# A change to a kernel

A Trainium2 kernel in Tile for eight cores. Each change is traced through the code before it is run; then its result is given, and at the end why.

## The inputs

From the reference program:

~~~python
D_MODEL = 1024
BATCH = 1
SEQ = 1024
DEPTH = 2
N_A_LAYERS = DEPTH // 2
N_B_LAYERS = DEPTH - N_A_LAYERS
HEAD_DIM = 64
MIX_WIDTH = D_MODEL
MEM_HEADS = 4
MEM_WIDTH = MEM_HEADS * HEAD_DIM
N_MEM = 256
LRU_WIDTH = MIX_WIDTH - MEM_WIDTH
LRU_BLOCKS = 6
LRU_BLOCK = LRU_WIDTH // LRU_BLOCKS
CONV_WIDTH = 4
LRU_C = 8.0
SWA_Q_HEADS = (MIX_WIDTH - MEM_WIDTH) // HEAD_DIM
SWA_KV_HEADS = 4
SWA_GROUP = SWA_Q_HEADS // SWA_KV_HEADS
KV_WIDTH = SWA_KV_HEADS * HEAD_DIM
WINDOW = 128
BLOCK = 128
ROPE_DIM = HEAD_DIM // 4
ROPE_THETA = 500000.0
D_FF = -(-8 * D_MODEL // (3 * 256)) * 256
A_IN_WIDTH = 2 * LRU_WIDTH + MEM_WIDTH
B_IN_WIDTH = SWA_Q_HEADS * HEAD_DIM + MEM_WIDTH
EPS = 1e-6
NEG_INF = -1e30
kernel_name = "hybrid_rglru_swa_sink_yoco"
_drawn_inputs = setup_float32
def setup_float32(seed: int = 0) -> dict:
    key = jax.random.key(0)
    ks = jax.random.split(key, 24)
    def nrm(k, shape, scale):
        return jax.random.normal(k, shape, dtype=jnp.float32) * scale
    def gain(k, shape):
        return 1.0 + 0.05 * jax.random.normal(k, shape, dtype=jnp.float32)
    u = jax.random.uniform(ks[14], (N_A_LAYERS, LRU_WIDTH), dtype=jnp.float32,
                           minval=0.81, maxval=0.998)
    a0 = jnp.sqrt(u)
    lru_lambda = jnp.log(a0) - jnp.log1p(-a0)
    return {
        "x": nrm(ks[0], (BATCH, SEQ, D_MODEL), 1.0),
        "mem": nrm(ks[1], (BATCH, N_MEM, D_MODEL), 1.0),
        "norm_mix_pre": gain(ks[2], (DEPTH, D_MODEL)),
        "norm_mix_post": gain(ks[3], (DEPTH, D_MODEL)),
        "norm_ffn_pre": gain(ks[4], (DEPTH, D_MODEL)),
        "norm_ffn_post": gain(ks[5], (DEPTH, D_MODEL)),
        "mem_norm": gain(ks[6], (D_MODEL,)),
        "w_mem_kv": nrm(ks[7], (DEPTH, D_MODEL, 2 * MEM_WIDTH), D_MODEL ** -0.5),
        "w_in_a": nrm(ks[8], (N_A_LAYERS, D_MODEL, A_IN_WIDTH), D_MODEL ** -0.5),
        "conv_w": nrm(ks[9], (N_A_LAYERS, CONV_WIDTH, LRU_WIDTH), CONV_WIDTH ** -0.5),
        "conv_b": nrm(ks[10], (N_A_LAYERS, LRU_WIDTH), 0.02),
        "w_gate_r": nrm(ks[11], (N_A_LAYERS, LRU_BLOCKS, LRU_BLOCK, LRU_BLOCK), LRU_BLOCK ** -0.5),
        "b_gate_r": nrm(ks[12], (N_A_LAYERS, LRU_WIDTH), 0.02),
        "w_gate_i": nrm(ks[13], (N_A_LAYERS, LRU_BLOCKS, LRU_BLOCK, LRU_BLOCK), LRU_BLOCK ** -0.5),
        "b_gate_i": nrm(ks[15], (N_A_LAYERS, LRU_WIDTH), 0.02),
        "lru_lambda": lru_lambda,
        "norm_kv": gain(ks[16], (D_MODEL,)),
        "w_kv_shared": nrm(ks[17], (D_MODEL, 2 * KV_WIDTH), D_MODEL ** -0.5),
        "w_in_b": nrm(ks[18], (N_B_LAYERS, D_MODEL, B_IN_WIDTH), D_MODEL ** -0.5),
        "sinks": nrm(ks[19], (N_B_LAYERS, SWA_Q_HEADS), 1.0),
        "w_out": nrm(ks[20], (DEPTH, MIX_WIDTH, D_MODEL), MIX_WIDTH ** -0.5),
        "w_ffn_in": nrm(ks[21], (DEPTH, D_MODEL, 2 * D_FF), D_MODEL ** -0.5),
        "w_ffn_out": nrm(ks[22], (DEPTH, D_FF, D_MODEL), D_FF ** -0.5),
    }
def setup_float32(seed=0):
    import zlib
    import numpy as np
    out = dict(_drawn_inputs(seed))
    spreads = {}
    factors = {'mem_norm': 2.816, 'b_gate_r': 8.0, 'b_gate_i': 7.689, 'sinks': 18.023, 'norm_kv': 7.444}
    for name, (base, spread) in spreads.items():
        noise = np.random.default_rng([zlib.crc32(name.encode()), seed]).standard_normal(out[name].shape)
        drawn = base * np.exp(spread * noise) if base else spread * noise
        out[name] = __import__('jax').numpy.asarray(drawn.astype(out[name].dtype))
    for name, factor in factors.items():
        out[name] = (out[name] * factor).astype(out[name].dtype)
    return out
def setup_inputs():
    return {k: jnp.asarray(v).astype(jnp.bfloat16) for k, v in setup_float32(0).items()}
~~~

## The kernel

This version passes the check below.

~~~python
from contextlib import ExitStack
import numpy as np
import ml_dtypes
from concourse import bass, mybir
from concourse.libnrt import PhysicalAddress
from concourse.replica_groups import get_dma_mask_from_physical, logical_to_physical_core_id
BF = mybir.dt.bfloat16
F32 = mybir.dt.float32
ALU = mybir.AluOpType
ACTF = mybir.ActivationFunctionType
AX = mybir.AxisListType
POOL = mybir.EngineType.Pool
G8 = [list(range(8))]
EPS = 1e-6
D = 1024
FF = 2816
FH = FF // 2
GROUPS = [(0, 4), (4, 4), (8, 3)]
def input_shard_spec():
    return {}
def _consts():
    bf = ml_dtypes.bfloat16
    ident = np.eye(128, dtype=np.float32).astype(bf)
    per = np.zeros((8, 128, 80), np.float32)
    for r in range(8):
        p, h = r // 2, r % 2
        for b in range(3):
            for s in range(8):
                on = 1.0 if (s % 2 == h and s < 2 * p) else 0.0
                i = b * 8 + s
                if s == 0:
                    per[r, :, i] = 0.0
                    per[r, :, 24 + i] = 0.0
                else:
                    per[r, :, i] = on
                    per[r, :, 24 + i] = 1.0 - on
                per[r, :, 48 + i] = on
        per[r, :, 72] = 0.5 if p == 0 else 0.0
        per[r, :, 73] = 1.0 if p > 0 else 0.0
        per[r, :, 74] = 1.0 - h
        per[r, :, 75] = float(h)
    q = np.arange(128)[:, None]
    c = np.arange(256)[None, :]
    rel = q + 128 - c
    ok = (rel >= 0) & (rel < 128)
    mask = np.zeros((8, 128, 256), np.float32)
    for r in range(8):
        o = ok & ((r > 0) | (c >= 128))
        mask[r] = np.where(o, 0.0, -1e30)
    inv = 1.0 / (500000.0 ** (np.arange(0, 16, 2, dtype=np.float32) / np.float32(16)))
    ang = np.arange(1024, dtype=np.float32)[:, None] * inv[None, :].astype(np.float32)
    cs, sn = np.cos(ang), np.sin(ang)
    rope = np.concatenate([cs, cs, sn, sn], axis=1).astype(np.float32)
    return ident, per, mask.astype(bf), rope
def kernel(tc, ins, outs):
    nc = tc.nc
    ident_np, per_np, mask_np, rope_np = _consts()
    c_ident = nc.inline_tensor(ident_np, name="c_ident")
    c_per = nc.inline_tensor(per_np, name="c_per")
    c_mask = nc.inline_tensor(mask_np, name="c_mask")
    c_rope = nc.inline_tensor(rope_np, name="c_rope")
    pid = nc.sync.partition_id()
    hh = pid % 2
    pp = pid // 2
    es = ExitStack()
    const = es.enter_context(tc.sbuf_pool(name="const", bufs=1))
    wts = es.enter_context(tc.sbuf_pool(name="wts", bufs=1))
    ffw = es.enter_context(tc.sbuf_pool(name="ffw", bufs=1))
    act = es.enter_context(tc.sbuf_pool(name="act", bufs=1))
    rcv = es.enter_context(tc.sbuf_pool(name="rcv", bufs=1))
    psA = es.enter_context(tc.psum_pool(name="psA", bufs=8))
    def bankA(name="bA"):
        return psA.tile([128, 512], F32, name=name, tag="bA")
    def bankAh(name="bAh"):
        return psA.tile([128, 1024], BF, name=name, tag="bA")
    def mm(out, l, r, start, stop, **k):
        return nc.tensor.matmul(out, lhsT=l, rhs=r, start=start, stop=stop, **k)
    SYNC = mybir.DependencyInfo(mybir.DependencyClass.Sync, mybir.DependencyReason.DATA)
    def behind(i, j):
        tc.add_manual_dep(i.ins, j.ins.name, SYNC, reason="pace loads")
    recent = []
    def ld(out, in_, pace=0, after=None):
        i = nc.sync.dma_start(out=out, in_=in_)
        if pace and len(recent) >= pace:
            behind(i, recent[-pace])
        if after is not None:
            behind(i, after)
        recent.append(i)
        return i
    carry_g = rcv.tile([128, 8, 6], F32, name="carry_g")
    rmix = rcv.tile([128, 2, D], BF, name="rmix")
    rhn = [rcv.tile([128, 8, 128], BF, name=f"rhn{l}") for l in range(2)]
    rff = [rcv.tile([128, D], BF, name=f"rff{l}") for l in range(2)]
    rkv = rcv.tile([128, 768], BF, name="rkv")
    rout = rcv.tile([128, 8, D], BF, name="rout")
    rdum = rcv.tile([128, 24], BF, name="rdum")
    mes = ExitStack()
    ma = mes.enter_context(tc.sbuf_pool(name="mixa", bufs=1))
    warm = const.tile([128, 1], F32, name="warm")
    nc.vector.memset(warm[:], 0.0)
    nc.scalar.preload_act_table_set("natural_log_exp_and_others")
    wz = const.tile([128, 512], BF, name="wz")
    nc.vector.memset(wz[:], 0.0)
    x2 = ma.tile([128, 2, D], BF, name="x2", tag="x2")
    xh = act.tile([128, D], BF, name="xh", tag="ho")
    xs = ins["x"][0]
    for t in range(2):
        ld(x2[:, t, :], xs[bass.ds(pp * 256 + t * 128, 128), :])
    ld(xh[0:3, :], xs[bass.ds((pp * 256 + 1021) % 1024, 3), :])
    sc = nc.scalar.dma_start
    ident = const.tile([128, 128], BF, name="ident")
    sc(out=ident[:], in_=c_ident[:, :])
    vA = const.tile([16, 128], BF, name="vA")
    vB = const.tile([56, 128], BF, name="vB")
    vC = const.tile([24, 128], BF, name="vC")
    sc(out=vA[:], in_=ins["norm_mix_pre"].rearrange("l (k p) -> (l k) p", p=128))
    sc(out=vB[0:24, :], in_=ins["conv_w"][0].rearrange("j (b p) -> (j b) p", p=128))
    gq = nc.gpsimd.dma_start
    for i, n in enumerate(["conv_b", "b_gate_r", "b_gate_i", "lru_lambda"]):
        gq(out=vB[24 + 6 * i:30 + 6 * i, :], in_=ins[n][0].rearrange("(b p) -> b p", p=128))
    gq(out=vB[48:56, :], in_=ins["mem_norm"].rearrange("(k p) -> k p", p=128))
    gq(out=vC[0:16, :], in_=ins["norm_ffn_pre"].rearrange("l (k p) -> (l k) p", p=128))
    gq(out=vC[16:24, :], in_=ins["norm_kv"].rearrange("(k p) -> k p", p=128))
    wA = wts.tile([128, 8, 1024], BF, name="wA0", tag="wA")
    wina = ins["w_in_a"][0].rearrange("(k p) c -> p k c", p=128)
    for kh in range(2):
        ld(wA[:, kh * 4:kh * 4 + 4, 0:384], wina[:, kh * 4:kh * 4 + 4, bass.ds(hh * 384, 384)])
    per = const.tile([128, 80], F32, name="per")
    ld(per[:], c_per[bass.ds(pid, 1), :, :].rearrange("o p c -> p (o c)"))
    wg = wts.tile([128, 2, 3, 128], BF, name="wg")
    ld(wg[:, 0], ins["w_gate_r"][0][bass.ds(hh * 3, 3)].rearrange("b i j -> i b j"))
    ld(wg[:, 1], ins["w_gate_i"][0][bass.ds(hh * 3, 3)].rearrange("b i j -> i b j"))
    mem = [act.tile([128, D], BF, name=f"mem{t}", tag="xn", bufs=2) for t in range(2)]
    for t in range(2):
        ld(mem[t][:], ins["mem"][0][t * 128:(t + 1) * 128, :])
    ld(wA[:, :, 384:768], wina[:, :, bass.ds(768 + hh * 384, 384)])
    wmkv = ins["w_mem_kv"]
    wmk0 = wts.tile([128, 8, 2, 128], BF, name="wmk0")
    ld(wmk0[:, :, 0, :], wmkv[0].rearrange("(k p) c -> p k c", p=128)[:, :, bass.ds(hh * 128, 128)])
    ld(wA[:, :, 768:896], wina[:, :, bass.ds(1536 + hh * 128, 128)])
    ld(wmk0[:, :, 1, :], wmkv[0].rearrange("(k p) c -> p k c", p=128)[:, :, bass.ds(256 + hh * 128, 128)])
    wO = wts.tile([128, 8, D], BF, name="wO0", tag="wO")
    ld(wO[:, 0:3, :], ins["w_out"][0][bass.ds(hh * 384, 384), :].rearrange("(k p) c -> p k c", p=128))
    ld(wO[:, 3, :], ins["w_out"][0][bass.ds(768 + hh * 128, 128), :])
    xo = act.tile([128, D], BF, name="xo")
    ld(xo[:], xs[bass.ds(pid * 128, 128), :])
    wM = wts.tile([128, 8, 512], BF, name="wM0", tag="wM")
    ld(wM[:], wmkv[1].rearrange("(k p) c -> p k c", p=128))
    gpost = [None] * 4
    def load_gpost(i, after=None):
        g = const.tile([128, D], BF, name=f"gpost{i}", tag="gpost", bufs=2)
        ld(g[:], ins["norm_mix_post" if i % 2 == 0 else "norm_ffn_post"][i // 2:i // 2 + 1, :].broadcast_to([128, D]),
           pace=2, after=after)
        gpost[i] = g
    def load_win(l, after={}):
        win = ffw.tile([128, 8, 2, FH], BF, name=f"win{l}", tag="win")
        src = ins["w_ffn_in"][l].rearrange("(k p) c -> p k c", p=128)
        i = 0
        for (t0, n) in GROUPS:
            for g in range(2):
                for kh in range(4):
                    ld(win[:, kh * 2:kh * 2 + 2, g, t0 * 128:(t0 + n) * 128],
                       src[:, kh * 2:kh * 2 + 2, bass.ds(g * FF + hh * FH + t0 * 128, n * 128)], pace=3,
                       after=after.get(i))
                    i += 1
        return win
    def load_wout(l, after=None):
        wout = ffw.tile([128, 11, D], BF, name=f"wou{l}", tag="wou")
        srco = ins["w_ffn_out"][l][bass.ds(hh * FH, FH), :].rearrange("(k p) c -> p k c", p=128)
        for a in range(0, 11, 2):
            b = min(a + 2, 11)
            ld(wout[:, a:b, :], srco[:, a:b, :], pace=2, after=after)
        return wout
    identf = const.tile([128, 128], F32, name="identf")
    onesf = const.tile([128, 128], F32, name="onesf")
    nc.gpsimd.memset(onesf[:], 1.0)
    mhalf = const.tile([128, 1], F32, name="mhalf")
    nc.gpsimd.memset(mhalf[:], -0.5)
    nc.gpsimd.tensor_copy(identf[:], ident[:])
    zz = const.tile([128, 256], F32, name="zz")
    nc.gpsimd.memset(zz[:], 0.0)
    diag = const.tile([128, 12, 128], BF, name="diag")
    def columns(v, n, name):
        ps = bankAh()
        nc.tensor.transpose(ps[:, 0:n], v[:], ident[0:n, 0:n])
        o = const.tile([128, n], F32, name=name)
        nc.vector.tensor_copy(o[:], ps[:, 0:n])
        return o
    uid = [0]
    last_junk = [None]
    def sq_sum(src, n=128):
        uid[0] += 1
        ss = act.tile([128, 4], F32, name=f"ss{uid[0]}", tag="ss", bufs=4)
        junk = act.tile([128, D], BF, name=f"jk{uid[0]}", tag="jk", bufs=1)
        o = 0
        for i, s in enumerate(src):
            w = s.shape[-1]
            nc.scalar.activation(junk[0:n, o:o + w], s, ACTF.Square, accum_out=ss[0:n, i:i + 1])
            o += w
        last_junk[0] = junk
        return ss
    def rstd_of(src, n=128):
        ss = sq_sum(src, n)
        r = act.tile([128, 1], F32, name=f"rs{uid[0]}", tag="rs", bufs=8)
        c = ss[0:n, 0:1]
        if len(src) == 3:
            nc.gpsimd.tensor_scalar(c, c, ss[0:n, 1:2], None, op0=ALU.add)
        if len(src) == 1:
            nc.gpsimd.tensor_scalar(c, c, float(D * EPS), None, op0=ALU.add)
        else:
            m = len(src) - 1
            nc.gpsimd.tensor_scalar(c, c, ss[0:n, m:m + 1], float(D * EPS), op0=ALU.add, op1=ALU.add)
        nc.gpsimd.tensor_tensor(r[0:n], ss[0:n, 0:1], mhalf[0:n], op=ALU.pow)
        return r
    def transposed(xn, n=128):
        o = []
        for a, b in ((0, 5), (5, 8)):
            ps = bankAh()
            for k in range(a, b):
                nc.tensor.transpose(ps[:, (k - a) * n:(k - a + 1) * n], xn[0:n, k * 128:(k + 1) * 128], ident[0:n, 0:n])
            o.append(ps[:, 0:(b - a) * n].rearrange("p (k t) -> p k t", k=b - a))
        return o
    def gain_evac(out, ps, g):
        nc.vector.tensor_tensor(out, ps, g.unsqueeze(2).broadcast_to(list(ps.shape)), op=ALU.mult)
    def gain_evac2(out, ps, g, both=False):
        gain_evac(out[:, 0:5, :], ps[0], g[:, 0:5])
        if both:
            gain_evac(out[:, 5:8, :], ps[1], g[:, 5:8])
            return
        for k in range(5, 8):
            nc.scalar.activation(out[:, k, :], ps[1][:, k - 5, :], ACTF.Copy, scale=g[:, k:k + 1])
    def keep_warm(src, n):
        ps = bankA()
        for i in range(n):
            mm(ps[:, 0:src.shape[-1]], wz[:, 0:128], src, True, True)
    HALF = [slice(0, 512), slice(512, 1024)]
    PART = [slice(0, 640), slice(640, 1024)]
    TRI = [slice(0, 512), slice(512, 768), slice(768, 1024)]
    def post(l, halves, base, outs_, parts=HALF):
        r = rstd_of([halves(i) for i in range(len(parts))])
        gm = act.tile([128, D], F32, name=f"gm{l}", tag="pt", bufs=1)
        for i, s in enumerate(parts):
            nc.vector.scalar_tensor_tensor(gm[:, s], halves(i), 32.0, gpost[l][:, s], op0=ALU.mult, op1=ALU.mult)
        def write(o, which=(0, 1)):
            for s in [PART[i] for i in which]:
                nc.vector.scalar_tensor_tensor(o[:, s], gm[:, s], r[:], base[:, s], op0=ALU.mult, op1=ALU.add)
        for o in outs_:
            write(o)
        return write
    def normed2(h):
        r = rstd_of([h[:, s] for s in PART])
        keep_warm(last_junk[0][:, 512:1024], 6)
        uid[0] += 1
        r32 = act.tile([128, 1], F32, name=f"rr{uid[0]}", tag="rs", bufs=8)
        xn = act.tile([128, D], BF, name=f"xn{uid[0]}", tag="xn", bufs=2)
        nc.vector.tensor_scalar(xn[:, 0:640], h[:, 0:640], r[:], 32.0, op0=ALU.mult, op1=ALU.mult)
        nc.gpsimd.tensor_scalar(r32[:], r[:], 32.0, None, op0=ALU.mult)
        nc.scalar.activation(xn[:, 640:1024], h[:, 640:1024], ACTF.Copy, scale=r32[:])
        return xn
    with tc.collective(
        replica_groups=G8,
        shared_outs=[carry_g[:], rmix[:], rhn[0][:], rhn[1][:], rff[0][:], rff[1][:], rkv[:], rout[:], rdum[:]],
        sems=8,
    ) as cc:
        S_CAR, S_MIX, S_HN0, S_HN1, S_FF0, S_FF1, S_KV, S_OUT = cc.sems
        def share_engines(base, target, node, want):
            ph = [logical_to_physical_core_id(base + r, node, trn_type="TRN2") for r in range(8)]
            masks = [get_dma_mask_from_physical(ph[r], ph[target]) for r in range(8)]
            load = [0] * 16
            res = {}
            for r in sorted(range(8), key=lambda r: (bin(masks[r]).count("1"), r)):
                es_ = sorted((e for e in range(16) if masks[r] >> e & 1), key=lambda e: (load[e], e))[:want]
                for e in es_:
                    load[e] += 1
                res[r] = es_
            return res
        def p2p(sem, fn, n=256, eng=16, gather=False):
            for arm in tc.SwitchCoreId([POOL], n=n):
                lg = arm.logical
                rank = lg % 8
                ps = arm.pa.phys
                used = 0
                todo = fn(rank)
                transfers = []
                for (target, src, dst, *want_) in todo:
                    pd = logical_to_physical_core_id(lg - rank + target, arm.node_id_4 & 1, trn_type="TRN2")
                    free = get_dma_mask_from_physical(ps, pd) & ~used
                    want = want_[0] if want_ else eng // len(todo)
                    es_ = [e for e in range(16) if free >> e & 1][:want]
                    if gather:
                        es_ = share_engines(lg - rank, target, arm.node_id_4 & 1, want)[rank]
                    m = sum(1 << e for e in es_)
                    used |= m
                    pa = PhysicalAddress.from_phys(pd)
                    transfers.append(bass.RemoteDMATransfer(
                        dma_engine_mask=m, srcs=[src],
                        dsts=[bass.Dst(dst, rid=pa.rid, pnc=pa.pnc, write_sem=sem.sem)],
                        alu_op=bass.HOSTGEN_ALU_COPY))
                if transfers:
                    cc.remote_dma_fused(transfers)
        def mem_scores(pool, q_of, k_of, nm_):
            ps = [bankA() for b in range(2)]
            for c in range(2):
                for b in range(2):
                    mm(ps[b][:, c * 256:(c + 1) * 256], q_of(b, c), k_of(b, c), True, True)
            return ps
        def mem_soft(pool, ps, nm_, pr):
            nm = pool.tile([128, 4], F32, name=nm_ + "nm")
            for b in range(2):
                nc.vector.tensor_reduce(nm[:, 2 * b:2 * b + 2], ps[b][:].rearrange("p (u m) -> p u m", u=2), axis=AX.X,
                                        op=ALU.max, negate=True)
            sm = pool.tile([128, 4], F32, name=nm_ + "sm")
            for u in range(4):
                nc.scalar.activation(pr[:, u, :], ps[u // 2][:, (u % 2) * 256:(u % 2 + 1) * 256], ACTF.Exp,
                                     bias=nm[:, u:u + 1], accum_out=sm[:, u:u + 1])
            return pr, sm
        def mem_scale(pr, sm):
            nc.vector.reciprocal(sm[:], sm[:])
            for u in range(4):
                nc.vector.tensor_scalar(pr[:, u, :], pr[:, u, :], sm[:, u:u + 1], None, op0=ALU.mult)
        def mem_out(pr, pT, v_of, out_of):
            pt = bankAh()
            for u in range(4):
                for m in range(2):
                    i = u * 2 + m
                    nc.tensor.transpose(pt[:, i * 128:(i + 1) * 128], pr[:, u, m * 128:(m + 1) * 128], ident[:])
            nc.vector.tensor_copy(pT.rearrange("p a b -> p (a b)"), pt[:])
            po = bankA()
            for c in range(2):
                for b in range(2):
                    for m in range(2):
                        mm(po[b * 64:(b + 1) * 64, c * 128:(c + 1) * 128], v_of(b, c, m), pT[:, (b * 2 + c) * 2 + m, :],
                           m == 0, m == 1)
            nc.scalar.copy(out_of, po[:, 0:256])
        def rows_diag(rs, widths, name):
            out = []
            for i, (r, w) in enumerate(zip(rs, widths)):
                dg = ma.tile([128, 128], F32, name=f"{name}d{i}", tag="dg", bufs=3)
                nc.vector.tensor_scalar(dg[0:w, 0:w], identf[0:w, 0:w], r[0:w], 32.0, op0=ALU.mult, op1=ALU.mult)
                out.append(dg)
            return out
        def rows(dgs, widths):
            ps = bankA()
            o = 0
            for dg, w in zip(dgs, widths):
                mm(ps[:, o:o + w], onesf[0:w, :], dg[0:w, 0:w], True, True)
                o += w
            return ps
        man = tc.manual_schedule(engines={mybir.EngineType.PE, mybir.EngineType.DVE, mybir.EngineType.Activation, POOL})
        man.__enter__()
        pack = ffw.tile([128, 11, D], BF, name="pack", tag="wou")[:].rearrange("p a b -> p (a b)")
        hn = pack[:, 0:2080].rearrange("p (k t) -> p k t", k=8)
        xr = ma.tile([128, 3, 260], BF, name="xr")
        xc = ma.tile([128, 3, 256], BF, name="xc")
        memT = pack[:, 2080:4128].rearrange("p (k t) -> p k t", k=8)
        R0 = ma.tile([128, 260], F32, name="R0")
        keep_warm(wz[:], 9)
        rx = [None] * 3
        xt = []
        ssh = act.tile([128, 1], F32, name="ssh")
        jh = act.tile([128, D], F32, name="jh", tag="f")
        rx[0] = act.tile([128, 1], F32, name="rsh")
        nc.vector.scalar_tensor_tensor(jh[0:3, :], xh[0:3, :], 1.0, xh[0:3, :], op0=ALU.mult, op1=ALU.mult, accum_out=ssh[0:3, :])
        for t in range(2):
            rx[1 + t] = rstd_of([x2[:, t, :]])
            xt.append(transposed(x2[:, t, :]))
            if t == 0:
                vecA = columns(vA, 16, "vecA")
                g_mix = [vecA[:, 0:8], vecA[:, 8:16]]
                gain_evac2(hn[:, :, 3:131], xt[0], g_mix[0], both=True)
        nc.gpsimd.tensor_scalar(ssh[0:3, :], ssh[0:3, :], float(D * EPS), None, op0=ALU.add)
        nc.gpsimd.tensor_tensor(rx[0][0:3], ssh[0:3, :], mhalf[0:3], op=ALU.pow)
        hps = bankAh()
        for k in range(8):
            nc.tensor.transpose(hps[:, k * 4:k * 4 + 3], xh[0:3, k * 128:(k + 1) * 128], ident[0:3, 0:3])
        gain_evac2(hn[:, :, 131:259], xt[1], g_mix[0])
        gain_evac(hn[:, :, 0:3], hps[:, 0:32].rearrange("p (k t) -> p k t", k=8)[:, :, 0:3], g_mix[0])
        keep_warm(wz[:], 4)
        vec = columns(vB, 56, "vecB")
        g_mem = vec[:, 48:56]
        v8 = vec[:, 0:48].rearrange("p (g b) -> p g b", g=8)
        sel = const.tile([128, 8, 3], F32, name="sel")
        nc.vector.tensor_scalar(sel[:], v8[:, :, 0:3], per[:, 74:75], None, op0=ALU.mult)
        nc.vector.scalar_tensor_tensor(sel[:], v8[:, :, 3:6], per[:, 75:76], sel[:], op0=ALU.mult, op1=ALU.add)
        cb, b_r, b_i, lam = (sel[:, 4 + i, :] for i in range(4))
        xr_ps = []
        def proj_xr(b):
            ps = bankA()
            for k in range(8):
                mm(ps[:, 0:259], wA[:, k, b * 128:(b + 1) * 128], hn[:, k, 0:259], k == 0, k == 7)
            xr_ps.append(ps)
        def scale_xr(b):
            nc.vector.tensor_tensor(xr[:, b, 0:259], xr_ps[b][:, 0:259], R0[:, 0:259], op=ALU.mult)
        dgx = rows_diag(rx, (3, 128, 128), "R0")
        for b in range(3):
            for j in range(4):
                i = j * 3 + b
                e = nc.gpsimd if (b, j) in ((1, 2), (1, 3), (2, 0), (2, 1), (2, 2), (2, 3)) else nc.vector
                e.tensor_scalar(diag[:, i, :], ident[:], sel[:, j, b:b + 1], None, op0=ALU.mult)
        rm = [None] * 2
        mt = [None] * 2
        proj_xr(0)
        psR = rows(dgx, (3, 128, 128))
        proj_xr(1)
        rm[0] = rstd_of([mem[0][:]])
        l1 = const.tile([128, 3], F32, name="l1")
        nc.scalar.activation(l1[:], lam, ACTF.Abs)
        nc.scalar.activation(l1[:], l1[:], ACTF.Exp, scale=-1.0)
        nc.scalar.activation(l1[:], l1[:], ACTF.Ln, bias=1.0)
        nc.scalar.activation(R0[:, 0:3], psR[:, 0:3], ACTF.Copy, scale=per[:, 73:74])
        nc.scalar.copy(R0[:, 3:259], psR[:, 3:259])
        rm[1] = rstd_of([mem[1][:]])
        nc.gpsimd.memset(rout[:], 0.0)
        nc.scalar.activation(warm[:], warm[:], ACTF.Tanh)
        ls4 = const.tile([128, 3], F32, name="ls4")
        hb = const.tile([128, 6], F32, name="hb")
        nc.vector.tensor_scalar(hb[:].rearrange("p (g b) -> p g b", g=2), sel[:, 5:7, :], 0.5, None, op0=ALU.mult)
        def f32tile(tag, name, **k):
            return act.tile([128, D], F32, name=name, tag=tag, **k)[:, 0:768].rearrange("p (b t) -> p b t", b=3)
        tr = ma.tile([128, 3, 256], BF, name="tr")
        ti = ma.tile([128, 3, 256], BF, name="ti")
        av = f32tile("h", "av", bufs=2)
        uu = f32tile("h", "uu", bufs=2)
        mu = f32tile("pt", "mu")
        hl = f32tile("f", "hl")
        srs = ma.tile([128, 3], F32, name="srs")
        csend = ma.tile([128, 6], F32, name="csend")
        def conv(b):
            ps2 = bankA()
            for j in range(4):
                mm(ps2[:, 0:256], diag[:, j * 3 + b, :], xr[:, b, j:j + 256], j == 0, j == 3)
            nc.vector.tensor_scalar(xc[:, b, :], ps2[:, 0:256], cb[:, b:b + 1], None, op0=ALU.add)
        def gates(b):
            ps = bankA()
            for gi in range(2):
                mm(ps[:, gi * 256:gi * 256 + 256], wg[:, gi, b, :], xc[:, b, :], True, True)
            nc.scalar.activation(tr[:, b, :], ps[:, 0:256], ACTF.Tanh, bias=hb[:, b:b + 1], scale=0.5,
                                 accum_out=srs[:, b:b + 1])
            nc.scalar.activation(av[:, b, :], tr[:, b, :], ACTF.Exp, bias=ls4[:, b:b + 1], scale=ls4[:, b:b + 1])
            nc.scalar.activation(ti[:, b, :], ps[:, 256:512], ACTF.Tanh, bias=hb[:, 3 + b:4 + b], scale=0.5)
        def gate_fin(b):
            m = mu[:, b, :]
            nc.vector.scalar_tensor_tensor(m, av[:, b, :], -1.0, av[:, b, :], op0=ALU.mult, op1=ALU.mult)
            nc.vector.tensor_scalar(m, m, -1.0, 1.0, op0=ALU.max, op1=ALU.add)
            nc.vector.scalar_tensor_tensor(uu[:, b, :], ti[:, b, :], 1.0, xc[:, b, :], op0=ALU.add, op1=ALU.mult)
        nc.vector.tensor_scalar(ls4[:], lam, 0.0, None, op0=ALU.min)
        nc.vector.tensor_tensor(ls4[:], ls4[:], l1[:], op=ALU.subtract)
        nc.vector.tensor_scalar(ls4[:], ls4[:], 4.0, None, op0=ALU.mult)
        gps = []
        gts = []
        gg = ma.tile([128, 3, 256], BF, name="gg")
        yT = ma.tile([128, 4, 256], BF, name="yT")
        def gate_proj(b):
            ps = bankA()
            for k in range(8):
                mm(ps[:, 0:256], wA[:, k, 384 + b * 128:512 + b * 128], hn[:, k, 3:259], k == 0, k == 7)
            gps.append(ps)
        def gate_in(b):
            gt = ma.tile([128, 256], F32, name="gt", tag="gt", bufs=3)
            nc.vector.tensor_tensor(gt[:], gps[b][:, 0:256], R0[:, 3:259], op=ALU.mult)
            gts.append(gt)
        def mem_up(t):
            gain_evac(memT[:, 0:5, t * 128:(t + 1) * 128], mt[t][0], g_mem[:, 0:5])
            gain_evac(memT[:, 5:8, t * 128:(t + 1) * 128], mt[t][1], g_mem[:, 5:8])
        scale_xr(0)
        conv(0)
        scale_xr(1)
        proj_xr(2)
        gates(0)
        conv(1)
        scale_xr(2)
        gate_proj(0)
        gates(1)
        conv(2)
        gate_proj(1)
        gates(2)
        gate_proj(2)
        mt[0] = transposed(mem[0][:])
        psq = bankA()
        for k in range(8):
            mm(psq[:, 0:256], wA[:, k, 768:896], hn[:, k, 3:259], k == 0, k == 7)
        mt[1] = transposed(mem[1][:])
        keep_warm(wz[:], 7)
        gate_fin(0)
        gate_fin(1)
        dgm = rows_diag(rm, (128, 128), "Rm")
        sg = ma.tile([128, 3], F32, name="sg")
        nc.vector.scalar_tensor_tensor(sg[:], srs[:], 256.0, ls4[:], op0=ALU.add, op1=ALU.mult)
        nc.scalar.activation(csend[:, 0:3], sg[:], ACTF.Exp)
        gate_fin(2)
        for b in range(3):
            nc.scalar.activation(mu[:, b, :], mu[:, b, :], ACTF.Sqrt, scale=0.25)
        for b in range(3):
            gate_in(b)
        def mult_u(b, e):
            nc.vector.tensor_tensor(mu[:, b, 0:1], mu[:, b, 0:1], per[:, 72:73], op=ALU.max)
            e.tensor_tensor(uu[:, b, :], uu[:, b, :], mu[:, b, :], op=ALU.mult)
        def scan0(b):
            nc.vector.tensor_tensor_scan(hl[:, b, :], av[:, b, :], uu[:, b, :], 0.0, op0=ALU.mult, op1=ALU.add)
        mult_u(0, nc.vector)
        mult_u(1, nc.gpsimd)
        scan0(0)
        mult_u(2, nc.vector)
        scan0(1)
        scan0(2)
        cl = nc.vector.tensor_copy(csend[:, 3:6].unsqueeze(2), hl[:, :, 255:256])
        inc = cc.remote_dma_broadcast_einops(carry_g[:], csend[:], remote_sem=S_CAR, repeat="R p f -> S p R f")
        for b in range(3):
            nc.scalar.activation(gg[:, b, :], gts[b][:], ACTF.Gelu_apprx_tanh)
        nc.scalar.preload_act_table_set("exp_and_others")
        mem_up(0)
        mem_up(1)
        psRm = rows(dgm, (128, 128))
        Rm = act.tile([128, 260], F32, name="Rm")
        nc.vector.tensor_copy(Rm[:, 0:256], psRm[:, 0:256])
        mkT0 = ma.tile([128, 256], F32, name="mkT0")
        mv0 = ma.tile([128, 2, 128], BF, name="mv0")
        mqT = ma.tile([128, 256], F32, name="mqT")
        nc.vector.scalar_tensor_tensor(mqT[:], psq[:, 0:256], 0.125, R0[:, 3:259], op0=ALU.mult, op1=ALU.mult)
        psk = bankA()
        for k in range(8):
            mm(psk[:, 0:256], wmk0[:, k, 0, :], memT[:, k, :], k == 0, k == 7)
        nc.vector.tensor_tensor(mkT0[:], psk[:, 0:256], Rm[:, 0:256], op=ALU.mult)
        psc = mem_scores(ma, lambda b, c: mqT[b * 64:(b + 1) * 64, c * 128:(c + 1) * 128],
                         lambda b, c: mkT0[b * 64:(b + 1) * 64, :], "m0")
        psv0 = bankA()
        for t in range(2):
            for k in range(8):
                mm(psv0[:, t * 128:t * 128 + 128], memT[:, k, t * 128:(t + 1) * 128], wmk0[:, k, 1, :],
                   k == 0, k == 7)
        keep_warm(wz[:], 6)
        pr, sm = mem_soft(ma, psc, "m0", pack[:, 4128:5152].rearrange("p (u m) -> p u m", u=4))
        for t in range(2):
            nc.vector.tensor_scalar(mv0[:, t, :], psv0[:, t * 128:t * 128 + 128], rm[t][:], 32.0,
                                    op0=ALU.mult, op1=ALU.mult)
        cc.wait_inc(S_CAR, inc, acquire=[carry_g[:]])
        ca = ma.tile([128, 3, 8], F32, name="ca")
        cbt = ma.tile([128, 3, 8], F32, name="cbt")
        v3 = lambda o: per[:, o:o + 24].rearrange("p (b s) -> p b s", b=3)
        nc.vector.tensor_tensor(ca[:], carry_g[:, :, 0:3].rearrange("p s b -> p b s"), v3(0), op=ALU.mult)
        nc.vector.tensor_tensor(cbt[:], carry_g[:, :, 3:6].rearrange("p s b -> p b s"), v3(48), op=ALU.mult)
        nc.vector.tensor_tensor(ca[:], ca[:], v3(24), op=ALU.add)
        cs = ma.tile([128, 3, 8], F32, name="cs")
        nc.vector.tensor_tensor_scan(cs[:].rearrange("p b s -> p (b s)"), ca[:].rearrange("p b s -> p (b s)"),
                                     cbt[:].rearrange("p b s -> p (b s)"), 0.0, op0=ALU.mult, op1=ALU.add)
        def scan1(b, e):
            nc.vector.tensor_tensor_scan(hl[:, b, :], av[:, b, :], uu[:, b, :], cs[:, b, 7:8], op0=ALU.mult, op1=ALU.add)
            e.tensor_tensor(yT[:, b, :], hl[:, b, :], gg[:, b, :], op=ALU.mult)
        scan1(0, nc.gpsimd)
        nc.vector.reciprocal(sm[:], sm[:])
        for u in range(4):
            nc.scalar.activation(pr[:, u, :], pr[:, u, :], ACTF.Copy, scale=sm[:, u:u + 1])
        scan1(1, nc.gpsimd)
        scan1(2, nc.vector)
        keep_warm(wz[:], 3)
        mem_out(pr, pack[:, 5152:6176].rearrange("p (u m) -> p u m", u=8), lambda b, c, m: mv0[:, m, b * 64:(b + 1) * 64], yT[:, 3, :])
        part = ma.tile([128, 2, D], BF, name="part", tag="x2")
        cps = []
        psw = [[bankA() for n in range(2)] for t in range(2)]
        for t in range(2):
            for n in range(2):
                for k in range(4):
                    mm(psw[t][n][:], yT[:, k, t * 128:(t + 1) * 128], wO[:, k, n * 512:(n + 1) * 512], k == 0, k == 3)
                cps.append((nc.vector.tensor_copy if n == 0 else nc.scalar.copy)(part[:, t, HALF[n]], psw[t][n][:]))
        p2p(S_MIX, lambda r: [(r - r % 2 + t, part[:, t, :], rmix[:, r % 2, :]) for t in range(2)], n=128)
        load_gpost(0, after=cl)
        win0 = load_win(0, after={12: cps[-2]})
        mkT1 = act.tile([128, 2, 256], BF, name="mkT1")
        mv1 = act.tile([128, 2, 256], BF, name="mv1")
        psk = bankA()
        for j in range(2):
            for k in range(8):
                mm(psk[:, j * 256:(j + 1) * 256], wM[:, k, j * 128:(j + 1) * 128], memT[:, k, :], k == 0, k == 7)
        psv = bankA()
        for t in range(2):
            for k in range(8):
                mm(psv[:, t * 256:(t + 1) * 256], memT[:, k, t * 128:(t + 1) * 128], wM[:, k, 256:512],
                   k == 0, k == 7)
        vec = columns(vC, 24, "vecC")
        g_ffn = [vec[:, 0:8], vec[:, 8:16]]
        g_kv = vec[:, 16:24]
        r32m = act.tile([128, 2], F32, name="r32m")
        for t in range(2):
            nc.gpsimd.tensor_scalar(r32m[:, t:t + 1], rm[t][:], 32.0, None, op0=ALU.mult)
        Rm_, psk_, psv_ = Rm, psk, psv
        def mem1_up():
            nc.vector.tensor_tensor(mkT1[:], psk_[:].rearrange("p (j t) -> p j t", j=2),
                                    Rm_[:, 0:256].unsqueeze(1).broadcast_to([128, 2, 256]), op=ALU.mult)
            for t in range(2):
                nc.scalar.activation(mv1[:, t, :], psv_[:, t * 256:(t + 1) * 256], ACTF.Copy, scale=r32m[:, t:t + 1])
        cc.wait_inc(S_MIX, 16, acquire=[rmix[:]])
        mes.close()
        keep_warm(wz[:], 14)
        mixed = act.tile([128, D], F32, name="mixed", tag="f")
        for s in PART:
            nc.vector.tensor_tensor(mixed[:, s], rmix[:, 0, s], rmix[:, 1, s], op=ALU.add)
        h1 = act.tile([128, D], F32, name="h1", tag="h", bufs=2)
        post(0, lambda i: mixed[:, PART[i]], xo, [h1], parts=PART)
        def ffn(l, h_in, win, S_HN, S_FF, fp, later):
            xn = normed2(h_in)
            hT = fp.tile([128, 8, 128], BF, name=f"hT{l}")
            gain_evac2(hT, transposed(xn), g_ffn[l])
            p2p(S_HN, lambda r: [(r ^ 1, hT[:], rhn[l][:])], n=128)
            if l == 0:
                mem1_up()
            mids = []
            wout = None
            for who, src in enumerate((hT, rhn[l])):
                if who == 1:
                    cc.wait_inc(S_HN, 16, acquire=[rhn[l][:]])
                mid = fp.tile([128, 11, 128], BF, name=f"mid{l}{who}")
                for (t0, n) in GROUPS:
                    pg = bankA()
                    pu = bankA()
                    for i in range(n):
                        f = (t0 + i) * 128
                        for g, ps in enumerate((pg, pu)):
                            for k in range(8):
                                m_ = mm(ps[:, i * 128:(i + 1) * 128], win[:, k, g, f:f + 128], src[:, k, :],
                                        k == 0, k == 7)
                                if wout is None:
                                    wout = later(m_)
                    sl = fp.tile([128, 512], BF, name="sl", tag="sl", bufs=2)
                    nc.scalar.activation(sl[:, 0:n * 128], pg[:, 0:n * 128], ACTF.Silu)
                    nc.vector.tensor_tensor(mid[:, t0:t0 + n, :].rearrange("p a b -> p (a b)"), sl[:, 0:n * 128],
                                            pu[:, 0:n * 128], op=ALU.mult)
                mids.append(mid)
            if l == 0:
                nc.scalar.preload_act_table(ACTF.Exp)
            fpart = fp.tile([128, D], BF, name=f"fp{l}")
            def outp(mid, evac):
                for c in TRI:
                    w = c.stop - c.start
                    ps = bankA()
                    for k in range(11):
                        mm(ps[:, 0:w], mid[:, k, :], wout[:, k, c], k == 0, k == 10)
                    evac(c, ps[:, 0:w])
            outp(mids[1], lambda c, ps: nc.scalar.copy(fpart[:, c], ps))
            p2p(S_FF, lambda r: [(r ^ 1, fpart[:], rff[l][:])], n=128)
            cc.wait_inc(S_FF, 16, acquire=[rff[l][:]])
            f = act.tile([128, D], F32, name=f"f{l}", tag="f")
            outp(mids[0], lambda c, ps: nc.vector.tensor_tensor(f[:, c], ps, rff[l][:, c], op=ALU.add))
            if l == 0:
                keep_warm(wz[:], 8)
            return f
        L1 = {}
        def later0(m_):
            w = load_wout(0, after=m_)
            load_gpost(1)
            wkv = wts.tile([128, 8, 512], BF, name="wkv", tag="wM")
            ld(wkv[:], ins["w_kv_shared"].rearrange("(k p) c -> p k c", p=128), pace=2)
            wB = wts.tile([128, 8, 1024], BF, name="wB", tag="wA")
            for i in range(4):
                ld(wB[:, 2 * i:2 * i + 2], ins["w_in_b"][0].rearrange("(k p) c -> p k c", p=128)[:, 2 * i:2 * i + 2], pace=2)
            wO1 = wts.tile([128, 8, D], BF, name="wO1", tag="wO")
            for i in range(4):
                ld(wO1[:, 2 * i:2 * i + 2, :],
                   ins["w_out"][1][256 * i:256 * i + 256, :].rearrange("(g d) c -> d g c", d=128), pace=2)
            rope = const.tile([128, 32], F32, name="rope")
            ld(rope[:], c_rope[bass.ds(pid * 128, 128), :], pace=2)
            msk = const.tile([128, 256], BF, name="msk")
            ld(msk[:], c_mask[bass.ds(pid, 1), :, :].rearrange("o p c -> p (o c)"), pace=2)
            snk = const.tile([128, 12], BF, name="snk")
            ld(snk[:], ins["sinks"][0:1, :].broadcast_to([128, 12]), pace=2)
            L1.update(wkv=wkv, wB=wB, wO1=wO1, rope=rope, msk=msk, snk=snk)
            return w
        with tc.sbuf_pool(name="ff0", bufs=1, reuse_waits="tile") as fp:
            f0 = ffn(0, h1, win0, S_HN0, S_FF0, fp, later0)
            load_gpost(2)
            win1 = load_win(1)
        wkv, wB, wO1, rope, msk, snk = (L1[k] for k in ("wkv", "wB", "wO1", "rope", "msk", "snk"))
        h2 = act.tile([128, D], F32, name="h2", tag="h", bufs=2)
        h2b = act.tile([128, D], BF, name="h2b", tag="xn", bufs=2)
        write_h = post(1, lambda i: f0[:, TRI[i]], h1, [h2b], parts=TRI)
        with tc.sbuf_pool(name="mixb", bufs=1, reuse_waits="tile") as mb:
            snf = mb.tile([128, 12], F32, name="snf")
            nsk = mb.tile([128, 12], F32, name="nsk")
            nc.gpsimd.tensor_copy(snf[:], snk[:])
            nc.gpsimd.tensor_scalar(nsk[:], snf[:], -1.0, None, op0=ALU.mult)
            r2 = rstd_of([h2b[:, s] for s in PART])
            xt = transposed(h2b[:])
            hk = mb.tile([128, 8, 128], BF, name="hk")
            hq = mb.tile([128, 8, 128], BF, name="hq")
            gain_evac2(hk, xt, g_kv)
            gain_evac2(hq, xt, g_mix[1])
            rk = mb.tile([128, 2], F32, name="rk")
            rops = mb.tile([128, 2, 32], F32, name="rops")
            for i, f in enumerate((32.0, 4.0)):
                nc.gpsimd.tensor_scalar(rk[:, i:i + 1], r2[:], f, None, op0=ALU.mult)
                nc.gpsimd.tensor_scalar(rops[:, i, :], rope[:], r2[:], f, op0=ALU.mult, op1=ALU.mult)
            def do_rope(ps, H, i, dst):
                A = mb.tile([128, 8, 16], F32, name="rA", tag="rA", bufs=2)
                B = mb.tile([128, 8, 16], F32, name="rB", tag="rB", bufs=2)
                A, B = A[:, 0:H], B[:, 0:H]
                nc.vector.tensor_tensor(A, ps[:, :, 0:16], rops[:, i, 0:16].unsqueeze(1).broadcast_to([128, H, 16]), op=ALU.mult)
                nc.vector.tensor_tensor(B, ps[:, :, 0:16], rops[:, i, 16:32].unsqueeze(1).broadcast_to([128, H, 16]), op=ALU.mult)
                nc.vector.tensor_tensor(dst[:, :, 0:8], A[..., 0:8], B[..., 8:16], op=ALU.subtract)
                nc.vector.tensor_tensor(dst[:, :, 8:16], A[..., 8:16], B[..., 0:8], op=ALU.add)
            heads = lambda ap: ap.rearrange("p (h d) -> p h d", d=64)
            def proj(src, w, c0, n):
                ps = bankA()
                for k in range(8):
                    mm(ps[:, 0:n], src[:, k, :], w[:, k, c0:c0 + n], k == 0, k == 7)
                return ps
            kvx = mb.tile([128, 768], BF, name="kvx")
            ksb = mb.tile([128, 256], BF, name="ksb")
            qsb = mb.tile([128, 1024], BF, name="qsb")
            qT = mb.tile([128, 8, 128], BF, name="qT")
            oT = mb.tile([128, 8, 128], BF, name="oT")
            def q_up(j0, j1, eng):
                ps = bankAh()
                for j in range(j0, j1):
                    nc.tensor.transpose(ps[:, (j - j0) * 128:(j - j0 + 1) * 128], qsb[:, j * 128:(j + 1) * 128], ident[:])
                eng(qT[:, j0:j1, :].rearrange("p a b -> p (a b)"), ps[:, 0:(j1 - j0) * 128])
            def q_in(ps, c0):
                nc.vector.tensor_scalar(qsb[:, c0:c0 + 256], ps[:, 0:256], rk[:, 1:2], None, op0=ALU.mult)
                do_rope(heads(ps[:, 0:256]), 4, 1, heads(qsb[:, c0:c0 + 256]))
            psk = proj(hk, wkv, 0, 256)
            write_h(h2, (0,))
            nc.vector.tensor_scalar(ksb[:], psk[:, 0:256], rk[:, 0:1], None, op0=ALU.mult)
            do_rope(heads(psk[:, 0:256]), 4, 0, heads(ksb[:]))
            psv = proj(hk, wkv, 256, 256)
            nc.scalar.activation(kvx[:, 512:768], psv[:, 0:256], ACTF.Copy, scale=rk[:, 0:1])
            write_h(h2, (1,))
            psq0 = proj(hq, wB, 0, 256)
            kt = bankAh()
            for n in range(4):
                for d in range(2):
                    nc.tensor.transpose(kt[d * 64:(d + 1) * 64, n * 128:(n + 1) * 128], ksb[:, n * 64:(n + 1) * 64], ident[:])
            nc.vector.tensor_copy(kvx[:, 0:512], kt[:, 0:512])
            p2p(S_KV, lambda r: [((r + 1) % 8, kvx[:], rkv[:])], n=256, eng=8)
            q_in(psq0, 0)
            psq1 = proj(hq, wB, 256, 256)
            q_in(psq1, 256)
            psm_ = proj(hq, wB, 768, 256)
            nc.scalar.activation(qsb[:, 768:1024], psm_[:, 0:256], ACTF.Copy, scale=rk[:, 1:2])
            psq2 = proj(hq, wB, 512, 256)
            q_up(6, 8, nc.scalar.copy)
            psc = mem_scores(mb, lambda b, c: qT[b * 64:(b + 1) * 64, 6 + c, :],
                             lambda b, c: mkT1[b * 64:(b + 1) * 64, c, :], "m1")
            q_up(0, 4, nc.vector.tensor_copy)
            prb = ffw.tile([128, 11, D], BF, name="pack1", tag="wou")[:].rearrange("p a b -> p (a b)")[:, 0:4096].rearrange(
                "p (h m) -> p h m", h=16)
            nmx = mb.tile([128, 16], F32, name="nmx")
            sme = mb.tile([128, 16], F32, name="sme")
            es_ = mb.tile([128, 16], F32, name="es")
            rsm = mb.tile([128, 16], F32, name="rsm")
            osb = mb.tile([128, 1024], BF, name="osb")
            sps = {3: psc}
            def scores_own(i):
                ps = [bankA() for b in range(2)]
                sps[i] = ps
                for b in range(2):
                    mm(ps[b][:], ident[:], msk[:].unsqueeze(1).broadcast_to([128, 2, 256]), True, False, skip_group_check=True)
                scores_half(i, kvx, 128, False)
            def scores_half(i, kk, off, last):
                for c in range(2):
                    for b in range(2):
                        h = 4 * i + 2 * c + b
                        kv = h // 3
                        o = c * 256 + off
                        mm(sps[i][b][:, o:o + 128], qT[b * 64:(b + 1) * 64, h // 2, :],
                           kk[b * 64:(b + 1) * 64, kv * 128:(kv + 1) * 128], False, last and c == 1, skip_group_check=True)
            def soft_max(i):
                for b in range(2):
                    cs_ = slice(4 * i + b, 4 * i + b + 3, 2)
                    nc.vector.tensor_reduce(nmx[:, cs_], sps[i][b][:].rearrange("p (h m) -> p h m", h=2), axis=AX.X,
                                            op=ALU.max, negate=True)
                if i < 3:
                    cs_ = slice(4 * i, 4 * i + 4)
                    nc.vector.tensor_tensor(nmx[:, cs_], nmx[:, cs_], nsk[:, cs_], op=ALU.min)
                    nc.gpsimd.tensor_tensor(es_[:, cs_], snf[:, cs_], nmx[:, cs_], op=ALU.add)
            def soft_exp(i):
                for b in range(2):
                    for c in range(2):
                        h = 4 * i + 2 * c + b
                        nc.scalar.activation(prb[:, h, :], sps[i][b][:, c * 256:(c + 1) * 256], ACTF.Exp,
                                             bias=nmx[:, h:h + 1], accum_out=sme[:, h:h + 1])
                if i < 3:
                    nc.scalar.activation(es_[:, 4 * i:4 * i + 4], es_[:, 4 * i:4 * i + 4], ACTF.Exp)
            def pv(i, eng):
                pt = bankAh()
                for u in range(4):
                    for m in range(2):
                        j = u * 2 + m
                        nc.tensor.transpose(pt[:, j * 128:(j + 1) * 128], prb[:, 4 * i + u, m * 128:(m + 1) * 128], ident[:])
                pT = mb.tile([128, 8, 128], BF, name="pT", tag="pT", bufs=2)
                eng(pT[:].rearrange("p a b -> p (a b)"), pt[:])
                cs_ = slice(4 * i, 4 * i + 4)
                if i < 3:
                    nc.gpsimd.tensor_tensor(sme[:, cs_], sme[:, cs_], es_[:, cs_], op=ALU.add)
                nc.vector.reciprocal(rsm[:, cs_], sme[:, cs_])
                po = bankA()
                for u in range(4):
                    kv = (4 * i + u) // 3
                    for m in range(2):
                        if i == 3:
                            v = mv1[:, m, u * 64:(u + 1) * 64]
                        else:
                            v = (rkv, kvx)[m][:, 512 + kv * 64:512 + (kv + 1) * 64]
                        mm(po[:, u * 64:(u + 1) * 64], pT[:, u * 2 + m, :], v, m == 0, m == 1)
                nc.vector.tensor_tensor(heads(osb[:, i * 256:(i + 1) * 256]), heads(po[:, 0:256]),
                                        rsm[:, cs_].unsqueeze(2).broadcast_to([128, 4, 64]), op=ALU.mult)
            def o_up(i, eng):
                ps = bankAh()
                for j in range(2):
                    nc.tensor.transpose(ps[:, j * 128:(j + 1) * 128], osb[:, (2 * i + j) * 128:(2 * i + j + 1) * 128], ident[:])
                eng(oT[:, 2 * i:2 * i + 2, :].rearrange("p a b -> p (a b)"), ps[:, 0:256])
            soft_max(3)
            scores_own(0)
            soft_exp(3)
            q_in(psq2, 512)
            cc.wait_inc(S_KV, 8, acquire=[rkv[:]])
            scores_half(0, rkv, 0, True)
            soft_max(0)
            soft_exp(0)
            q_up(4, 6, nc.vector.tensor_copy)
            scores_own(1)
            scores_half(1, rkv, 0, True)
            soft_max(1)
            soft_exp(1)
            pv(3, nc.vector.tensor_copy)
            scores_own(2)
            scores_half(2, rkv, 0, True)
            keep_warm(wz[:], 3)
            soft_max(2)
            soft_exp(2)
            pv(0, nc.vector.tensor_copy)
            o_up(3, nc.vector.tensor_copy)
            keep_warm(wz[:], 3)
            pv(1, nc.vector.tensor_copy)
            o_up(0, nc.vector.tensor_copy)
            keep_warm(wz[:], 3)
            pv(2, nc.vector.tensor_copy)
            o_up(1, nc.scalar.copy)
            psm = [bankA() for n in range(2)]
            def w_out(j, n, first, last):
                mm(psm[n][:], oT[:, j, :], wO1[:, j, n * 512:(n + 1) * 512], first, last)
            for j in (6, 7, 0, 1, 2, 3):
                for n in range(2):
                    w_out(j, n, j == 6, False)
            o_up(2, nc.vector.tensor_copy)
            for n in range(2):
                for j in (4, 5):
                    w_out(j, n, False, j == 5)
            keep_warm(wz[:], 8)
            h3 = act.tile([128, D], F32, name="h3", tag="h", bufs=2)
            post(2, lambda i: psm[i][:], h2, [h3])
        def later1(m_):
            w = load_wout(1, after=m_)
            load_gpost(3)
            return w
        with tc.sbuf_pool(name="ff1", bufs=1, reuse_waits="tile") as fp:
            for step in range(2):
                p2p(S_OUT, lambda r: [(r, wz[:, 0:8], rdum[:, 8 * step:8 * step + 8], 16)] if r else [], n=256)
            f1 = ffn(1, h3, win1, S_HN1, S_FF1, fp, later1)
        ho = act.tile([128, D], BF, name="ho", tag="ho")
        post(3, lambda i: f1[:, TRI[i]], h3, [ho], parts=TRI)
        man.__exit__(None, None, None)
        p2p(S_OUT, lambda r: [(0, ho[:], rout[:, r, :], 4)], n=256, gather=True)
        cc.wait_inc(S_OUT, 32, acquire=[rout[:]])
    for i in range(4):
        (nc.sync if i % 2 == 0 else nc.scalar).dma_start(
            out=outs[0][0, i * 256:(i + 1) * 256, :].rearrange("(r p) f -> p r f", p=128), in_=rout[:, 2 * i:2 * i + 2, :])
    es.close()
~~~

## The check

Each version is built for the chip and then run in the instruction-level simulator with its race detector on. The run must end, and the outputs must be finite and agree with the reference within bounds. A version can fail by a data race, a semaphore race, a deadlock, NaN or inf, wrong values, a read of memory that it has not written, or a refusal by the build. The simulator fills memory that was never written with NaN and refuses most reads of bytes that still belong to an earlier tile. Tile gives a tile its slot at its first write; tiles of one tag take their slots in the order in which the code first writes them, while other ready work may be reordered; a deadlock over slots is found when the kernel is built. The race detector takes semaphore waits and drains, with what follows from them, as order. Queue order serves between TensorE's matmuls and transposes, except in the row-tile case below; on another engine it does not order a compute instruction's write after an earlier compute instruction's read, whatever the distance. It also counts as data races, when nothing orders them, two engines on one PSUM bank and 32-partition quadrant, reads included; two matmuls from different row tiles of one tiling mode into one bank and quadrant; and two Pool instructions in which different Q7 cores both read or both write the same 16 partitions, the cores being counted from each operand's start partition. A wait on an engine's compute instruction covers its earlier compute instructions. Most reads of SBUF or PSUM bytes last written under another tensor's name are refused, padding included.

## Change 1, to the kernel above

~~~diff
--- before.py
+++ after.py
@@ -93,7 +93,7 @@
     rff = [rcv.tile([128, D], BF, name=f"rff{l}") for l in range(2)]
     rkv = rcv.tile([128, 768], BF, name="rkv")
     rout = rcv.tile([128, 8, D], BF, name="rout")
-    rdum = rcv.tile([128, 24], BF, name="rdum")
+    rdum = rcv.tile([128, 8], BF, name="rdum")
     mes = ExitStack()
     ma = mes.enter_context(tc.sbuf_pool(name="mixa", bufs=1))
     warm = const.tile([128, 1], F32, name="warm")
@@ -269,7 +269,9 @@
             load = [0] * 16
             res = {}
             for r in sorted(range(8), key=lambda r: (bin(masks[r]).count("1"), r)):
-                es_ = sorted((e for e in range(16) if masks[r] >> e & 1), key=lambda e: (load[e], e))[:want]
+                al = [e for e in range(16) if masks[r] >> e & 1]
+                st = len(al) // want
+                es_ = [al[(r + i * st) % len(al)] for i in range(want)]
                 for e in es_:
                     load[e] += 1
                 res[r] = es_
@@ -852,7 +854,7 @@
             return w
         with tc.sbuf_pool(name="ff1", bufs=1, reuse_waits="tile") as fp:
             for step in range(2):
-                p2p(S_OUT, lambda r: [(r, wz[:, 0:8], rdum[:, 8 * step:8 * step + 8], 16)] if r else [], n=256)
+                p2p(S_OUT, lambda r: [(r, wz[:, 0:8], rdum[:], 16)] if r else [], n=256)
             f1 = ffn(1, h3, win1, S_HN1, S_FF1, fp, later1)
         ho = act.tile([128, D], BF, name="ho", tag="ho")
         post(3, lambda i: f1[:, TRI[i]], h3, [ho], parts=TRI)
~~~

### Trace

1. The hunks, in order.
 - Hunk 1: `rdum` goes from `[128, 24]` to `[128, 8]` BF, 48 to 16 bytes per partition in pool `rcv`.
 - Hunk 2: `share_engines` picks engines by a stride from a start of `r`, instead of by least load. It is used only where `gather=True`, with `want` 4 and semaphore S_OUT.
 - Hunk 3: both trips of `for step in range(2)` name `rdum[:]` as destination, where they named columns 0:8 and 8:16.

2. Shapes. Source `wz[:, 0:8]` is [128, 8] BF and `rdum[:]` is now [128, 8] BF, so the two agree. `shared_outs` lists `rdum[:]`, which follows the tile's own shape. The pool only shrinks. No index beyond column 7 of `rdum` remains, so nothing runs out of bounds.

3. Can the new picker repeat an engine? A repeat would make `sum(1 << e for e in es_)` carry into a wrong bit. With 16 allowed engines, `st` = 4: r=0 gives positions 0, 4, 8, 12; r=3 gives 3, 7, 11, 15; r=7 gives 7, 11, 15, 3. With 8 allowed, `st` = 2: r=0 gives 0, 2, 4, 6; r=7 gives 7, 1, 3, 5. With 4 allowed, `st` = 1 and all four are taken. In general 3*st is below len(al) whenever len(al) is at least 4, so the four positions stay distinct modulo the length.

4. Could a list hold fewer than 4? The old slice `[:want]` would then have returned fewer engines, and rank 0 would have collected fewer than the 32 increments of `cc.wait_inc(S_OUT, 32, ...)`. The version before ended, with one increment per engine (S_KV: `eng=8`, wait 8; S_MIX: two senders of 8, wait 16). So each list has at least 4, and `st` is never 0.

5. Semaphore counts. Rank 0: `if r else []` sends it no dummies, and eight ranks send 4 increments each, 32 in all. Rank 1, and likewise ranks 4 and 7: two dummy transfers to itself, each on 16 engines, 32 in all. Both meet the final wait exactly. `load` is still updated but no longer steers anything; engine sharing among ranks alters pace, not destinations, since `rout[:, r, :]` differs per rank.

6. Do the two dummy transfers now collide? On rank 1, trip 0 issues a remote DMA to target 1 writing `rdum` bytes 0 to 15 on all 128 partitions, `write_sem=sem.sem`. Trip 1 issues another to the same target, with the same bytes and semaphore. Formerly they covered bytes 0–15 and 16–31 and were disjoint. Now they are two writes to one range.

7. What stands between them? The loop body is only the `p2p` call; `p2p` selects the arm, builds transfers and calls `cc.remote_dma_fused(transfers)`. No `wait_inc` on S_OUT appears until after the final gather, and that one asks for 32, the sum of both. Thus nothing printed makes the second issue wait for the first's 16. The source `wz` is only read there, so it gives no write dependency either.

8. Does sharing the Pool queue and all 16 engines order them? Both use mask bits 0–15 with the same shape, so the same engine may write the same partitions each time. The Trainium skill's DMA page says that a later descriptor may finish its write before an earlier one's, and that placing both DMAs on the same engine or queue is not a substitute for waiting on the completion semaphore. Issue order does not close this.

9. Does it matter that the values are equal zeros and that `rdum` is never read? It keeps the outputs right, but a race detector looks at accesses and order, not at values. The destination is a remote address governed by the hand-used semaphore S_OUT; whether the builder adds an edge between two remote writes of one shared output is not shown. The rest of the kernel gives every remote write its own bytes: `rhn0`/`rhn1`, `rff0`/`rff1`, `rout[:, r, :]`.

10. Weighing. The picker and the counts hold, and no wait can hang. The remaining fault is the write-after-write on `rdum`, on ranks 1 to 7, with no completion wait between the two dummy transfers. It is present on every schedule and comes before the final gather. The forecast is a data race; the doubt is an unseen ordering inside the collective helper.

Verdict before the run: it fails with a data race (chance of passing: 22 in 100).

### Result

The version failed with a data race.

~~~text
concourse.bass_interp.WorkerRaceCondition: Worker process crashed during simulation: 2 (exit code 1), 3 (exit code 1), 7 (exit code 1), 8 (exit code 1)
Worker 2 raised bass_rust.RaceCondition: Multi-core race on rdum_122: prior op issued by core 1, current op issued by core 1 (detected on core 1)
WRITE(rdum_122) without proper synchronization with prior op WRITE(rdum_122) that updates collective_7_88 to 16, but this WRITE only waited on collective_7_88 >= 0.
Prior Instruction I-2371 :  PL RemoteDMAHostgenTriggerAnt wait:S[monotonic_255]>=R[Pool_monotonic_255_cnt] out=[dt.bfloat16@rdum_122_set:[[8, 128], [1, 8]]] in=[dt.bfloat16@wz_129_set:[[512, 128], [1, 8]]] local_sem_update=SyncUpdate(sync_type='semaphore', id=131, ant_name='DMAHOSTGEN2_88', update_mode='sem-add-imm', update_value=16, update_reg=None) dma_engine_masks=[65535] alu_ops=[0] n_srcs=[1] n_dsts=[1] dst_core_ids=[5] dst_routing_ids=[0] dst_write_sems=[108] dst_write_sem_names=['collective_7_88'] src_core_ids=[256] src_read_sems=[256] src_read_sem_names=['']  layer=timed_kernel
Current Instruction I-2596 :  PL RemoteDMAHostgenTriggerAnt wait:S[monotonic_255]>=R[Pool_monotonic_255_cnt] out=[dt.bfloat16@rdum_122_set:[[8, 128], [1, 8]]] in=[dt.bfloat16@wz_129_set:[[512, 128], [1, 8]]] local_sem_update=SyncUpdate(sync_type='semaphore', id=132, ant_name='DMAHOSTGEN3_88', update_mode='sem-add-imm', update_value=16, update_reg=None) dma_engine_masks=[65535] alu_ops=[0] n_srcs=[1] n_dsts=[1] dst_core_ids=[5] dst_routing_ids=[0] dst_write_sems=[108] dst_write_sem_names=['collective_7_88'] src_core_ids=[256] src_read_sems=[256] src_read_sem_names=['']  layer=timed_kernel
Prior Instruction Traceback:
File "kernel.py", line 857, in kernel
p2p(S_OUT, lambda r: [(r, wz[:, 0:8], rdum[:], 16)] if r else [], n=256)
File "kernel.py", line 302, in p2p
cc.remote_dma_fused(transfers)
~~~

## Trying a fix

Step 6 found it: I-2371 and I-2596 both write `rdum_122` at `[[8, 128], [1, 8]]`, issued and detected on core 1. The second waited only on `collective_7_88 >= 0`, not 16. The repair gives each step its own bytes; 16 columns suffice, and the picker can stay.

~~~diff
--- before.py
+++ after.py
@@ -94,5 +94,5 @@
     rkv = rcv.tile([128, 768], BF, name="rkv")
     rout = rcv.tile([128, 8, D], BF, name="rout")
-    rdum = rcv.tile([128, 8], BF, name="rdum")
+    rdum = rcv.tile([128, 16], BF, name="rdum")
     mes = ExitStack()
     ma = mes.enter_context(tc.sbuf_pool(name="mixa", bufs=1))
@@ -855,5 +855,5 @@
         with tc.sbuf_pool(name="ff1", bufs=1, reuse_waits="tile") as fp:
             for step in range(2):
-                p2p(S_OUT, lambda r: [(r, wz[:, 0:8], rdum[:], 16)] if r else [], n=256)
+                p2p(S_OUT, lambda r: [(r, wz[:, 0:8], rdum[:, 8 * step:8 * step + 8], 16)] if r else [], n=256)
             f1 = ffn(1, h3, win1, S_HN1, S_FF1, fp, later1)
         ho = act.tile([128, D], BF, name="ho", tag="ho")
~~~

Columns 0:8 and 8:16 are disjoint and fill the 16 columns exactly, so the two unordered writes share no byte. Each transfer keeps its size, its 16 engines and its count, leaving 32 on every rank. The tile still stays below its former 24 columns. What remains is the strided picker, which the first fault could have hidden; its four engines are distinct and their destinations differ per rank, so that risk is small. Chance of passing: 93 in 100.

The patched version passed the check.

The run confirms that with separate halves of `rdum` the patched version passes in the simulator; it was not run on a chip. The patch cures the overlap and adds no wait. Separate bytes were one repair and not the only one: on ranks 1 to 7, holding the second send until the first one's count of 16 had arrived would also have ordered the two writes. It gives up the shared destination and part of the shrink: 16 columns, not 8, against 24 before the change. The strided picker passed with it. The printed code shows no other place to mend.

## Why change 1 failed

The Trainium skill's DMA page gives the rule: a shared queue or engine orders no two writes; only the full completion count does. Before the change, separate columns of `rdum` protected the sends.

On a chip only the checker objects: both sends copy the same `wz[:, 0:8]`, cleared once by `nc.vector.memset(wz[:], 0.0)`, no line reads `rdum`, and the counts reach 32 in either order.

The trace in hindsight. The forecast was right: steps 6, 7 and 8 decide it and hold.

Step 4 infers from "The version before ended" that every engine list holds at least 4. The masks are not printed, but the inference is sound, since a shorter list would have left rank 0 short of the 32 that its wait asks for. The patched version keeps the strided picker and still meets the 32, so the picker is no second fault in this check. Step 9's open doubt, "whether the builder adds an edge", is settled by the run as far as it matters here: no wait for the first send's count of 16 was added.

To carry over. When a change makes successive remote sends share one destination, check that each later send waits, directly or through a chain of waits, for the earlier one's full completion count, or give the sends separate bytes, even where the bytes are a dummy that nothing reads.
